# Interleaving of the first adaLN weight stream with the low-rank projection loads, with scratch placement and waits of the low phase

A Trainium2 kernel in raw Bass, reviewed for correctness before it was run.

## The reference

~~~python
import math
import jax
import jax.numpy as jnp
from jax import lax
import numpy as np
D_MODEL = 2048
BATCH = 1
SEQ = 256
DEPTH = 1
CHUNK = 64
EPS = 1e-5
SSD_EXPAND = 2
SSD_D_INNER = SSD_EXPAND * D_MODEL
SSD_HEAD_DIM = 64
SSD_HEADS = SSD_D_INNER // SSD_HEAD_DIM
SSD_GROUPS = 8
SSD_HEADS_PER_GROUP = SSD_HEADS // SSD_GROUPS
SSD_STATE = 128
SSD_CONV = 4
SSD_CONV_DIM = SSD_D_INNER + 2 * SSD_GROUPS * SSD_STATE
MLA_HEADS = 16
MLA_Q_RANK = 512
MLA_KV_RANK = 512
MLA_NOPE = 128
MLA_ROPE = 64
MLA_V = 128
MLA_QK = MLA_NOPE + MLA_ROPE
ROPE_THETA = 10000.0
Q_BLOCK = 128
N_BRANCH = 2
PEER_HEADS = 8
PEER_N_KEYS = 128
PEER_EXPERTS = PEER_N_KEYS * PEER_N_KEYS
PEER_TOPK = 16
PEER_D_KEY = 256
PEER_HALF = PEER_D_KEY // 2
PEER_TOKEN_BLOCK = 128
DEEPNORM_ALPHA = (2 * DEPTH) ** 0.25
DEEPNORM_BETA = (8 * DEPTH) ** -0.25
IN_WIDTHS = (SSD_D_INNER, SSD_CONV_DIM, SSD_HEADS, MLA_Q_RANK, MLA_KV_RANK, MLA_ROPE, N_BRANCH * D_MODEL)
IN_DIM = sum(IN_WIDTHS)
IN_OFFSETS = tuple(int(v) for v in np.cumsum(IN_WIDTHS)[:-1])
kernel_name = 'hybrid_ssd_mla_peer_chunk_causal'
def _normalize(x):
    xf = x.astype(jnp.float32)
    xc = xf - jnp.mean(xf, axis=-1, keepdims=True)
    return xc * lax.rsqrt(jnp.mean(xc * xc, axis=-1, keepdims=True) + EPS)
def layer_norm(x):
    return _normalize(x).astype(x.dtype)
def post_layer_norm(x, gain, bias):
    return (_normalize(x) * gain + bias).astype(x.dtype)
def rms_norm(x, gain):
    xf = x.astype(jnp.float32)
    y = xf * lax.rsqrt(jnp.mean(xf * xf, axis=-1, keepdims=True) + EPS)
    return (y * gain).astype(x.dtype)
def rope_tables(positions):
    inv_freq = ROPE_THETA ** (-jnp.arange(0, MLA_ROPE, 2, dtype=jnp.float32) / MLA_ROPE)
    ang = positions.astype(jnp.float32)[..., None] * inv_freq
    return jnp.cos(ang), jnp.sin(ang)
def apply_rope(x, cos, sin):
    x1, x2 = jnp.split(x.astype(jnp.float32), 2, axis=-1)
    return jnp.concatenate([x1 * cos - x2 * sin, x1 * sin + x2 * cos], axis=-1).astype(x.dtype)
def causal_depthwise_conv(x, w, bias):
    y = lax.conv_general_dilated(x, w.astype(x.dtype)[:, None, :], window_strides=(1,),
                                 padding=((SSD_CONV - 1, 0),),
                                 dimension_numbers=('NWC', 'WIO', 'NWC'),
                                 feature_group_count=x.shape[-1])
    return y + bias
def segsum_exp(a):
    cs = jnp.cumsum(a, axis=-1)
    diff = cs[..., :, None] - cs[..., None, :]
    n = a.shape[-1]
    mask = jnp.tril(jnp.ones((n, n), dtype=bool))
    return jnp.exp(jnp.where(mask, diff, -jnp.inf))
def ssd_chunked_scan(xs, dt, a, bm, cm):
    b, s = xs.shape[:2]
    nc = s // CHUNK
    g, hg, p, n = SSD_GROUPS, SSD_HEADS_PER_GROUP, SSD_HEAD_DIM, SSD_STATE
    xdt = (xs.astype(jnp.float32) * dt[..., None]).reshape(b, nc, CHUNK, g, hg, p)
    ad = (dt * a).reshape(b, nc, CHUNK, g, hg).transpose(0, 3, 4, 1, 2)
    bc = bm.astype(jnp.float32).reshape(b, nc, CHUNK, g, n)
    cc = cm.astype(jnp.float32).reshape(b, nc, CHUNK, g, n)
    a_cs = jnp.cumsum(ad, axis=-1)
    decay = segsum_exp(ad)
    cb = jnp.einsum('bclgn,bcsgn->bgcls', cc, bc)
    y_diag = jnp.einsum('bghcls,bcsghp->bclghp', cb[:, :, None] * decay, xdt)
    to_end = jnp.exp(a_cs[..., -1:] - a_cs).transpose(0, 3, 4, 1, 2)
    states = jnp.einsum('bclgn,bclghp->cbghpn', bc, xdt * to_end[..., None])
    chunk_decay = jnp.exp(a_cs[..., -1]).transpose(3, 0, 1, 2)
    def step(carry, inp):
        dec, st = inp
        return carry * dec[..., None, None] + st, carry
    init = jnp.zeros((b, g, hg, p, n), jnp.float32)
    _, prev = lax.scan(step, init, (chunk_decay, states))
    from_start = jnp.exp(a_cs).transpose(0, 3, 4, 1, 2)
    y_off = jnp.einsum('bclgn,cbghpn->bclghp', cc, prev) * from_start[..., None]
    return (y_diag + y_off).reshape(b, s, g * hg, p)
def ssd_branch(z, xbc, dt_raw, conv_w, conv_b, dt_bias, A_log, D_skip, norm_w, w_out):
    b, s, _ = z.shape
    xbc = jax.nn.silu(causal_depthwise_conv(xbc, conv_w, conv_b))
    xs, bm, cm = jnp.split(xbc, (SSD_D_INNER, SSD_D_INNER + SSD_GROUPS * SSD_STATE), axis=-1)
    xs = xs.reshape(b, s, SSD_HEADS, SSD_HEAD_DIM)
    bm = bm.reshape(b, s, SSD_GROUPS, SSD_STATE)
    cm = cm.reshape(b, s, SSD_GROUPS, SSD_STATE)
    dt = jax.nn.softplus(dt_raw.astype(jnp.float32) + dt_bias.astype(jnp.float32))
    a = -jnp.exp(A_log.astype(jnp.float32))
    y = ssd_chunked_scan(xs, dt, a, bm, cm) + xs.astype(jnp.float32) * D_skip.astype(jnp.float32)[:, None]
    yg = (y.reshape(b, s, SSD_D_INNER) * jax.nn.silu(z.astype(jnp.float32))).reshape(
        b, s, SSD_GROUPS, SSD_D_INNER // SSD_GROUPS)
    yg = yg * lax.rsqrt(jnp.mean(yg * yg, axis=-1, keepdims=True) + EPS)
    y = yg.reshape(b, s, SSD_D_INNER) * norm_w
    return jnp.dot(y.astype(z.dtype), w_out)
def chunk_causal_attention(q, k, v):
    b, s, nh, dqk = q.shape
    scale = dqk ** -0.5
    nblk = s // Q_BLOCK
    key_chunk = jnp.arange(s) // CHUNK
    q_blocks = q.reshape(b, nblk, Q_BLOCK, nh, dqk).transpose(1, 0, 2, 3, 4)
    def one_block(args):
        i, q_blk = args
        scores = jnp.einsum('bqhd,bkhd->bhqk', q_blk, k).astype(jnp.float32) * scale
        q_chunk = (i * Q_BLOCK + jnp.arange(Q_BLOCK)) // CHUNK
        mask = key_chunk[None, :] <= q_chunk[:, None]
        probs = jax.nn.softmax(jnp.where(mask, scores, -jnp.inf), axis=-1).astype(v.dtype)
        return jnp.einsum('bhqk,bkhd->bqhd', probs, v)
    out = lax.map(one_block, (jnp.arange(nblk), q_blocks))
    return out.transpose(1, 0, 2, 3, 4).reshape(b, s, nh, v.shape[-1])
def mla_branch(q_a, kv_a, k_r, cos, sin, q_norm_w, w_uq, kv_norm_w, w_ukv, w_o):
    b, s, _ = q_a.shape
    q = jnp.dot(rms_norm(q_a, q_norm_w), w_uq).reshape(b, s, MLA_HEADS, MLA_QK)
    q_nope, q_pe = jnp.split(q, (MLA_NOPE,), axis=-1)
    q_pe = apply_rope(q_pe, cos[:, :, None, :], sin[:, :, None, :])
    kv = jnp.dot(rms_norm(kv_a, kv_norm_w), w_ukv).reshape(b, s, MLA_HEADS, MLA_NOPE + MLA_V)
    k_nope, v = jnp.split(kv, (MLA_NOPE,), axis=-1)
    k_pe = apply_rope(k_r, cos, sin)
    qf = jnp.concatenate([q_nope, q_pe], axis=-1)
    kf = jnp.concatenate([k_nope, jnp.broadcast_to(k_pe[:, :, None, :], (b, s, MLA_HEADS, MLA_ROPE))], axis=-1)
    o = chunk_causal_attention(qf, kf, v)
    return jnp.dot(o.reshape(b, s, MLA_HEADS * MLA_V), w_o)
def peer_ffn(h, w_q, keys_1, keys_2, u_table, v_table):
    b, s, d = h.shape
    q = jnp.dot(h, w_q).reshape(b, s, PEER_HEADS, 2, PEER_HALF)
    s1 = jnp.einsum('bshd,kd->bshk', q[:, :, :, 0], keys_1)
    s2 = jnp.einsum('bshd,kd->bshk', q[:, :, :, 1], keys_2)
    v1, i1 = lax.top_k(s1, PEER_TOPK)
    v2, i2 = lax.top_k(s2, PEER_TOPK)
    n_cand = PEER_TOPK * PEER_TOPK
    cand_score = (v1[..., :, None] + v2[..., None, :]).reshape(b, s, PEER_HEADS, n_cand)
    cand_index = (i1[..., :, None] * PEER_N_KEYS + i2[..., None, :]).reshape(b, s, PEER_HEADS, n_cand)
    top_score, top_pos = lax.top_k(cand_score, PEER_TOPK)
    expert = jnp.take_along_axis(cand_index, top_pos, axis=-1)
    gate = jax.nn.softmax(top_score.astype(jnp.float32), axis=-1).astype(h.dtype)
    n_sel = PEER_HEADS * PEER_TOPK
    nb = (b * s) // PEER_TOKEN_BLOCK
    def block(args):
        h_blk, e_blk, g_blk = args
        u = jnp.take(u_table, e_blk, axis=0)
        act = jax.nn.gelu(jnp.einsum('td,ted->te', h_blk, u), approximate=False)
        v = jnp.take(v_table, e_blk, axis=0)
        return jnp.einsum('te,ted->td', g_blk * act, v)
    out = lax.map(block, (h.reshape(nb, PEER_TOKEN_BLOCK, d),
                          expert.reshape(nb, PEER_TOKEN_BLOCK, n_sel),
                          gate.reshape(nb, PEER_TOKEN_BLOCK, n_sel)))
    return out.reshape(b, s, d)
def hybrid_layer(x, c, cos, sin, w_ada, b_ada, w_in, b_gate, conv_w, conv_b, dt_bias, A_log, D_skip,
                 ssd_norm_w, w_ssd_out, q_norm_w, w_uq, kv_norm_w, w_ukv, w_mla_out, w_mix_out,
                 ln1_g, ln1_b, peer_w_q, peer_keys_1, peer_keys_2, peer_u, peer_v, ln2_g, ln2_b):
    b, s, d = x.shape
    ada = jnp.dot(jax.nn.silu(c), w_ada) + b_ada
    shift1, scale1, gate1, shift2, scale2, gate2 = jnp.split(ada[:, None, :], 6, axis=-1)
    h = layer_norm(x) * (1 + scale1) + shift1
    z, xbc, dt_raw, q_a, kv_a, k_r, g_logits = jnp.split(jnp.dot(h, w_in), IN_OFFSETS, axis=-1)
    y_ssd = ssd_branch(z, xbc, dt_raw, conv_w, conv_b, dt_bias, A_log, D_skip, ssd_norm_w, w_ssd_out)
    y_mla = mla_branch(q_a, kv_a, k_r, cos, sin, q_norm_w, w_uq, kv_norm_w, w_ukv, w_mla_out)
    g = jax.nn.sigmoid((g_logits + b_gate).astype(jnp.float32)).astype(x.dtype).reshape(b, s, N_BRANCH, d)
    mix = jnp.dot(g[:, :, 0] * y_ssd + g[:, :, 1] * y_mla, w_mix_out)
    x = post_layer_norm(DEEPNORM_ALPHA * x + (1 + gate1) * mix, ln1_g, ln1_b)
    h2 = layer_norm(x) * (1 + scale2) + shift2
    f = peer_ffn(h2, peer_w_q, peer_keys_1, peer_keys_2, peer_u, peer_v)
    return post_layer_norm(DEEPNORM_ALPHA * x + (1 + gate2) * f, ln2_g, ln2_b)
def setup_inputs(seed: int = 0) -> dict:
    key = jax.random.key(seed)
    ks = jax.random.split(key, 32)
    L = DEPTH
    f32 = jnp.float32
    def nrm(k, shape, scale):
        return jax.random.normal(k, shape, f32) * scale
    x = nrm(ks[0], (BATCH, SEQ, D_MODEL), 1.0)
    c = nrm(ks[1], (BATCH, D_MODEL), 1.0)
    offset = jax.random.randint(ks[2], (BATCH, 1), 0, 64, dtype=jnp.int32) * CHUNK
    positions = (offset + jnp.arange(SEQ, dtype=jnp.int32)[None, :]).astype(jnp.int32)
    w_ada = nrm(ks[3], (L, D_MODEL, 6 * D_MODEL), 0.25 * D_MODEL ** -0.5)
    b_ada = nrm(ks[4], (L, 6 * D_MODEL), 0.01)
    w_in = nrm(ks[5], (L, D_MODEL, IN_DIM), D_MODEL ** -0.5)
    b_gate = nrm(ks[6], (L, N_BRANCH * D_MODEL), 0.01)
    conv_w = jax.random.uniform(ks[7], (L, SSD_CONV, SSD_CONV_DIM), f32, -1.0, 1.0) * SSD_CONV ** -0.5
    conv_b = nrm(ks[8], (L, SSD_CONV_DIM), 0.01)
    dt0 = jnp.exp(jax.random.uniform(ks[9], (L, SSD_HEADS), f32, math.log(1e-3), math.log(1e-1)))
    dt_bias = dt0 + jnp.log(-jnp.expm1(-dt0))
    A_log = jnp.log(jax.random.uniform(ks[10], (L, SSD_HEADS), f32, 1.0, 16.0))
    D_skip = 1.0 + nrm(ks[11], (L, SSD_HEADS), 0.01)
    ssd_norm_w = 1.0 + nrm(ks[12], (L, SSD_D_INNER), 0.01)
    w_ssd_out = nrm(ks[13], (L, SSD_D_INNER, D_MODEL), SSD_D_INNER ** -0.5)
    q_norm_w = 1.0 + nrm(ks[14], (L, MLA_Q_RANK), 0.01)
    w_uq = nrm(ks[15], (L, MLA_Q_RANK, MLA_HEADS * MLA_QK), MLA_Q_RANK ** -0.5)
    kv_norm_w = 1.0 + nrm(ks[16], (L, MLA_KV_RANK), 0.01)
    w_ukv = nrm(ks[17], (L, MLA_KV_RANK, MLA_HEADS * (MLA_NOPE + MLA_V)), MLA_KV_RANK ** -0.5)
    w_mla_out = nrm(ks[18], (L, MLA_HEADS * MLA_V, D_MODEL), (MLA_HEADS * MLA_V) ** -0.5)
    w_mix_out = nrm(ks[19], (L, D_MODEL, D_MODEL), DEEPNORM_BETA * D_MODEL ** -0.5)
    ln1_g = 1.0 + nrm(ks[20], (L, D_MODEL), 0.01)
    ln1_b = nrm(ks[21], (L, D_MODEL), 0.01)
    peer_w_q = nrm(ks[22], (L, D_MODEL, PEER_HEADS * PEER_D_KEY), D_MODEL ** -0.5)
    peer_keys_1 = nrm(ks[23], (L, PEER_N_KEYS, PEER_HALF), PEER_HALF ** -0.5)
    peer_keys_2 = nrm(ks[24], (L, PEER_N_KEYS, PEER_HALF), PEER_HALF ** -0.5)
    peer_u = nrm(ks[25], (L, PEER_EXPERTS, D_MODEL), D_MODEL ** -0.5)
    peer_v = nrm(ks[26], (L, PEER_EXPERTS, D_MODEL), DEEPNORM_BETA)
    ln2_g = 1.0 + nrm(ks[27], (L, D_MODEL), 0.01)
    ln2_b = nrm(ks[28], (L, D_MODEL), 0.01)
    return {'x': x, 'c': c, 'positions': positions, 'w_ada': w_ada, 'b_ada': b_ada, 'w_in': w_in,
            'b_gate': b_gate, 'conv_w': conv_w, 'conv_b': conv_b, 'dt_bias': dt_bias, 'A_log': A_log,
            'D_skip': D_skip, 'ssd_norm_w': ssd_norm_w, 'w_ssd_out': w_ssd_out, 'q_norm_w': q_norm_w,
            'w_uq': w_uq, 'kv_norm_w': kv_norm_w, 'w_ukv': w_ukv, 'w_mla_out': w_mla_out,
            'w_mix_out': w_mix_out, 'ln1_g': ln1_g, 'ln1_b': ln1_b, 'peer_w_q': peer_w_q,
            'peer_keys_1': peer_keys_1, 'peer_keys_2': peer_keys_2, 'peer_u': peer_u, 'peer_v': peer_v,
            'ln2_g': ln2_g, 'ln2_b': ln2_b}
def reference(x, c, positions, w_ada, b_ada, w_in, b_gate, conv_w, conv_b, dt_bias, A_log, D_skip,
              ssd_norm_w, w_ssd_out, q_norm_w, w_uq, kv_norm_w, w_ukv, w_mla_out, w_mix_out,
              ln1_g, ln1_b, peer_w_q, peer_keys_1, peer_keys_2, peer_u, peer_v, ln2_g, ln2_b):
    cos, sin = rope_tables(positions)
    for l in range(DEPTH):
        x = hybrid_layer(x, c, cos, sin, w_ada[l], b_ada[l], w_in[l], b_gate[l], conv_w[l], conv_b[l],
                         dt_bias[l], A_log[l], D_skip[l], ssd_norm_w[l], w_ssd_out[l], q_norm_w[l],
                         w_uq[l], kv_norm_w[l], w_ukv[l], w_mla_out[l], w_mix_out[l], ln1_g[l], ln1_b[l],
                         peer_w_q[l], peer_keys_1[l], peer_keys_2[l], peer_u[l], peer_v[l],
                         ln2_g[l], ln2_b[l])
    return x
_drawn_inputs = setup_inputs
def setup_inputs(seed=0):
    import zlib
    import numpy as np
    out = dict(_drawn_inputs(seed))
    spreads = {}
    factors = {'b_gate': 7.424,
     'conv_b': 2.674,
     'D_skip': 11.486,
     'ssd_norm_w': 11.697,
     'q_norm_w': 8.0,
     'kv_norm_w': 7.633,
     'ln2_g': 32.173,
     'ln2_b': 30.903}
    for name, (base, spread) in spreads.items():
        noise = np.random.default_rng([zlib.crc32(name.encode()), seed]).standard_normal(out[name].shape)
        drawn = base * np.exp(spread * noise) if base else spread * noise
        out[name] = jnp.asarray(drawn.astype(out[name].dtype))
    for name, factor in factors.items():
        out[name] = (out[name] * factor).astype(out[name].dtype)
    return out
~~~

## The kernel before

This version deadlocked:

~~~text
DeadlockException: Deadlock detected!
simulate(): machine quiescent with 44 timeline(s) still parked — deadlock:
  core 0 I-12536: parked on SemWait { wait: SyncWait { sync_type: semaphore, id: 105, ant_name: Some("lo_ready"), wait_mode: sem_ge_imm, wait_value: Some(5), wait_reg: None }, receive_overhead_ns: 8 }
  core 0 I-1379: parked on DeviceAcquire { device: Engine { engine: PE, component: WAIT_STAGE }, role: OTHER, parts: DeviceParts { mask: 65535, mode: 0 } }
  core 0 I-1379: parked on SemWait { wait: SyncWait { sync_type: semaphore, id: 105, ant_name: Some("lo_ready"), wait_mode: sem_ge_imm, wait_value: Some(5), wait_reg: None }, receive_overhead_ns: 29 }
  core 0 I-1380: parked on DeviceAcquire { device: Engine { engine: PE, component: WAIT_STAGE }, role: OTHER, parts: DeviceParts { mask: 65535, mode: 0 } }
  core 0 I-1381: parked on DeviceAcquire { device: Engine { engine: PE, component: WAIT_STAGE }, role: OTHER, parts: DeviceParts { mask: 65535, mode: 0 } }
  core 0 I-1382: parked on DeviceAcquire { device: Engine { engine: PE, component: WAIT_STAGE }, role: OTHER, parts: DeviceParts { mask: 65535, mode: 0 } }
  core 0 I-1383: parked on DeviceAcquire { device: Engine { engine: PE, component: WAIT_STAGE }, role: OTHER, parts: DeviceParts { mask: 65535, mode: 0 } }
  core 0 I-1384: parked on DeviceAcquire { device: Engine { engine: PE, component: WAIT_STAGE }, role: OTHER, parts: DeviceParts { mask: 65535, mode: 0 } }
[cut]
~~~

Parts that the change does not touch are left out, as marked.

~~~python
import math
from contextlib import ExitStack
import numpy as np
import concourse.bass as bass
from concourse import mybir
F32 = mybir.dt.float32
F32R = mybir.dt.float32r
U32 = mybir.dt.uint32
I32 = mybir.dt.int32
ALU = mybir.AluOpType
ACT = mybir.ActivationFunctionType
AX_X = mybir.AxisListType.X
ds = bass.ds
P = 128
D = 2048
SEQ = 256
BLK = SEQ // P
DC = D // P
EPS = 1e-5
SSD_IN = 2 * D
HEADS = 64
HD = 64
GROUPS = 8
HG = HEADS // GROUPS
CONV_DIM = SSD_IN + 2 * GROUPS * P
CT = CONV_DIM // P
MLA_HEADS = 16
RANK = 512
RC = RANK // P
NOPE, ROPE, MV = 128, 64, 128
PEER_HEADS, KEYS, TOPK = 8, 128, 16
ALPHA = 2 ** 0.25
SCALE = (NOPE + ROPE) ** -0.5
W = 512
SBUF_START = 16384 - 32
QH, KVH = NOPE + ROPE, NOPE + MV
COL_Z = 0
COL_X = SSD_IN
COL_B = COL_X + SSD_IN
COL_C = COL_B + GROUPS * P
COL_DT = SSD_IN + CONV_DIM
COL_QA = COL_DT + HEADS
COL_KVA = COL_QA + RANK
COL_KR = COL_KVA + RANK
COL_G = COL_KR + ROPE
COL_END = COL_G + 2 * D
S_Z, S_X, S_LOW, S_G = 0, 8, 16, 18
C_ID, C_UP, C_ST, C_ONE, C_MK, C_MQ, C_IOTA, C_FREQ = 0, 128, 256, 384, 512, 768, 896, 912
C_EPS = 944
C_ALL = 945
COLS_T1, COLS_T2 = 120, 248
PC_CW = (0, 48, COLS_T1, COLS_T1 + 48)
PC_C, PC_QN, PC_KVN = 96, 112, 116
PC_NW, PC_CB, PC_BG, PC_ADA = COLS_T1 + 96, COLS_T2, COLS_T2 + 48, COLS_T2 + 80
COLS_ALL = 360
U_LOW = 0
U_ATT, N_ATT = 10, 8
U_MLA, N_MLA = 42, 8
U_SSD, N_SSD = 58, 20
U_G0, N_G0 = 138, 8
U_SO, N_SO = 154, 16
U_MIX, N_MIX = 186, 8
U_WQ, N_WQ = 202, 8
U_END = 218
ADA1, ADA_MLA, ADA_SSD, ADA_ALL = 8, 4, 8, 16
QUARTERS, ADA_V = 4, 7
# ... lines 67 to 95 left out
def build(nc, a, out, stop="all"):
    ctx = ExitStack()
    with ctx:
        KB = 1024
# ... lines 100 to 107 left out
        def sem(name):
            return ctx.enter_context(nc.semaphore(name))
# ... lines 110 to 123 left out
        st = sm("st", [P, 64])
        acc = sm("acc", [P, 2, W])
        bn = acc[:, 1, 0:48].rearrange("p (b k n) -> p b k n", k=4, n=6)
        ident = con[:, C_ID:C_ID + P]
        upper = con[:, C_UP:C_UP + P]
        strict = con[:, C_ST:C_ST + P]
        raw = at("raw", 14 * KB, [P, 4, 4, W])
        whi = at("whi", 46 * KB, [P, 2, 4, W], F32R)
        wlo = at("wlo", 62 * KB, [P, 2, 4, W], F32R)
        h_hi = at("h_hi", 78 * KB, [P, DC, SEQ], F32R)
        h_lo = at("h_lo", 94 * KB, [P, DC, SEQ], F32R)
        adabc = at("adabc", 78 * KB, [P, 4, D])
        gate1, shift2, scale2, gate2 = (adabc[:, j, :] for j in range(4))
        premix = at("premix", 110 * KB, [P, DC, SEQ])
        h2 = at("h2", 110 * KB, [P, BLK, D])
        x_in = at("x_in", 126 * KB, [P, BLK, D])
        xnT = at("xnT", 142 * KB, [P, DC, SEQ])
        oT = at("oT", 126 * KB, [P, DC, SEQ])
        cqT_hi = at("cqT_hi", 142 * KB, [P, RC, SEQ], F32R)
        cqT_lo = at("cqT_lo", 146 * KB, [P, RC, SEQ], F32R)
        ckT_hi = at("ckT_hi", 150 * KB, [P, RC, SEQ], F32R)
        ckT_lo = at("ckT_lo", 154 * KB, [P, RC, SEQ], F32R)
        yT = at("yT", 126 * KB, [P, 2 * DC, SEQ])
        yT_lo = at("yT_lo", 126 * KB, [P, 2 * DC, SEQ], F32R)
        mx_hi = at("mx_hi", 126 * KB, [P, DC, SEQ], F32R)
        mx_lo = at("mx_lo", 142 * KB, [P, DC, SEQ], F32R)
        h2_hi = at("h2_hi", 126 * KB, [P, DC, SEQ], F32R)
        h2_lo = at("h2_lo", 142 * KB, [P, DC, SEQ], F32R)
        ada_in = at("ada_in", 174 * KB, [P, 4, 4, W])
        ada1_acc = at("ada1_acc", 110 * KB, [P, 2, 2 * W])
        ada2_in = at("ada2_in", 190 * KB, [P, 4, 2, W])
        adarow = at("adarow", 206 * KB, [1, W])
        rows = at("rows", 158 * KB, [P, 3, P])
        krows = at("krows", 160 * KB, [P, 2, KEYS])
        posi = at("posi", 161 * KB, [P, BLK], I32)
        posf = at("posf", 161 * KB + 32, [P, BLK])
        ang = at("ang", 161 * KB + 64, [P, BLK, 32])
        turn = at("turn", 161 * KB + 512, [P, BLK, 32])
        angs = at("angs", 162 * KB, [P, 2, BLK, 32])
        cn = at("cn", 158 * KB, [P, BLK, RANK])
        junk = at("junk", 162 * KB, [P, RANK])
        sp = [at(f"sp{j}", 166 * KB + 512 * j, [P, BLK, HEADS]) for j in range(6)]
        krt = at("krt", 170 * KB, [P, BLK, ROPE])
        krs = at("krs", 170 * KB + 512, [P, BLK, ROPE])
        dk = at("dk", 172 * KB, [64, 2, SEQ])
        kpe2 = at("kpe2", 171 * KB, [P, BLK, 2, ROPE])
        qn = at("qn", 158 * KB, [P, 4, SEQ])
        kn = at("kn", 162 * KB, [P, 4, SEQ])
        vt = at("vt", 166 * KB, [P, BLK, 4 * MV])
        qr = at("qr", 170 * KB, [P, BLK, 4, ROPE])
        qrt = at("qrt", 172 * KB, [P, BLK, 4, ROPE])
        qrs = at("qrs", 174 * KB, [P, BLK, 4, ROPE])
        qpeT = at("qpeT", 176 * KB, [P, 2, SEQ])
        probs = at("probs", 178 * KB, [P, 4, 3 * P])
        pT = at("pT", 184 * KB, [P, 4, 3 * P])
        kpeT = at("kpeT", 125 * KB, [P, SEQ])
        oT_hi = at("oT_hi", 158 * KB, [P, DC, SEQ], F32R)
        oT_lo = at("oT_lo", 174 * KB, [P, DC, SEQ], F32R)
        xc = at("xc", 158 * KB, [P, 4, SEQ])
        bcT = at("bcT", 162 * KB, [P, 2, SEQ])
        x_tok = at("x_tok", 164 * KB, [P, BLK, W])
        xdt = at("xdt", 168 * KB, [P, BLK, W])
        xend = at("xend", 172 * KB, [P, W])
        zs = at("zs", 174 * KB, [P, BLK, W])
        yg = at("yg", 178 * KB, [P, BLK, W])
        rad = at("rad", 182 * KB, [P, 2, 4, P])
        mt = at("mt", 186 * KB, [P, BLK, HG, P])
        cbm = at("cbm", 194 * KB, [P, 3, P])
        yjunk = at("yjunk", 196 * KB, [P, W])
        g0 = at("g0", 192 * KB, [P, DC, SEQ])
        yT_hi = at("yT_hi", 158 * KB, [P, 2 * DC, SEQ], F32R)
        gtmp = at("gtmp", 190 * KB, [P, W])
        x1 = at("x1", 158 * KB, [P, BLK, D])
        ln1 = at("ln1", 174 * KB, [P, 2, D])
        mtmp = at("mtmp", 190 * KB, [P, W])
        ln2_junk = at("ln2_junk", 126 * KB, [P, D])
        qT = at("qT", 192 * KB, [P, DC, SEQ])
        ln2 = at("ln2", 174 * KB, [P, 2, D])
        ROWS = 8
# ... lines 203 to 227 left out
        ps = ctx.enter_context(nc.psum_tensor("ps", [P, 2, 2, W], F32))
        aux = ctx.enter_context(nc.psum_tensor("aux", [P, 4, W], F32))
# ... lines 230 to 232 left out
        hi_ready = sem("hi_ready")
        lo_ready = sem("lo_ready")
        pe_used = sem("pe_used")
        params_in = sem("params_in")
# ... lines 237 to 265 left out
        cn_hi_ready = sem("cn_hi_ready")
        cn_split = sem("cn_split")
        sp_x = sem("sp_x")
        sp_e = sem("sp_e")
# ... lines 270 to 350 left out
        probe_done = sem("probe_done")
        def unit(name, u, kcs=4):
            return a[name][ds(u * P, P), :].rearrange("p (kc n) -> p kc n", kc=kcs)
        ada_rows = nc.dram_tensor("ada_rows", (1, ADA_ALL * W), F32, kind="Internal").ap()
        order = ["setup", "low", "att", "mla", "ssd", "g0", "so", "mix", "h2", "wq", "all"]
        upto = order.index(stop)
        def on(phase):
            return order.index(phase) <= upto
        last_unit = {"setup": U_LOW, "low": U_ATT, "att": U_MLA, "mla": U_SSD, "ssd": U_G0, "g0": U_SO,
                     "so": U_MIX, "mix": U_WQ, "h2": U_WQ, "wq": U_END, "all": U_END}[stop]
        def full_count(base, j, i, per):
            return 16 * ((base + j) // 4 + 1) + i * (16 * (per // 4))
        block = ctx.enter_context(nc.Block())
        @block.sync
        def _(sp_):
            def load(base, j, i, per, src):
                n = base + j
                sp_.wait_ge(lo_ready, i * per + (n + 1))
                sp_.sem_inc(held, 1)
                kcs, width = src.shape[1:]
                dst = raw[:, n % 4, :, 0:width] if kcs == 4 else \
                    raw[:, n % 4].rearrange("p a b -> p (a b)")[:, 0:kcs * width].rearrange(
                        "p (kc n) -> p kc n", kc=kcs)
                sp_.dma_start(dst, src).then_inc(raw_full[n % 4], 16)
            def small_in(dst, src):
                sp_.dma_start(dst, src).then_inc(params_in, 16)
            small_in(con[:, :], a["consts"])
            for b in range(BLK):
                sp_.dma_start(x_in[:, b, :], a["x"][0, b * P:(b + 1) * P, :]).then_inc(x_loaded, 16)
            def ada1_chunk(q, j):
                n = 8 * q + j
                if n >= 4:
                    q0, j0 = divmod(n - 4, 8)
                    if j0 < ADA_V:
                        sp_.wait_ge(ada_used, q0 * ADA_V + j0 + 1)
                    else:
                        sp_.wait_ge(ada_pe_used, q0 * (8 - ADA_V) + j0 - ADA_V + 1)
                sp_.dma_start(ada_in[:, n % 4], unit("p_ada1", n)).then_inc(ada_full[n % 4], 16)
            for q in range(QUARTERS):
                for j in range(8):
                    ada1_chunk(q, j)
                if q:
                    for s in range(2):
                        load(U_LOW, 2 * (q - 1) + s, 0, 0, unit("p_in", S_LOW * 4 + 4 * s + q - 1))
            if on("low"):
                for s in range(2):
                    load(U_LOW, 6 + s, 0, 0, unit("p_in", S_LOW * 4 + 4 * s + 3))
                for k in range(2):
                    load(U_LOW, 8 + k, 0, 0, unit("p_dk", k, DC))
            if on("att"):
                with sp_.Fori(0, 4) as i:
                    for k in range(2):
                        load(U_ATT, k, i, N_ATT, unit("p_uq", i * 2 + k))
                    for k in range(2):
                        load(U_ATT, 2 + k, i, N_ATT, unit("p_ukv", i * 2 + k))
                    for q in range(4):
                        load(U_ATT, 4 + q, i, N_ATT, unit("p_in", i * 4 + ((S_G + 4) * 4 + q)))
            if on("mla"):
                with sp_.Fori(0, 2) as i:
                    for u in range(8):
                        load(U_MLA, u, i, N_MLA, unit("p_mo", i * 8 + u))
            if on("ssd"):
                with sp_.Fori(0, 4) as i:
                    for g in range(2):
                        for q in range(4):
                            load(U_SSD, 10 * g + q, i, N_SSD, unit("p_in", i * 8 + ((S_X + g) * 4 + q)))
                        for k in range(2):
                            load(U_SSD, 10 * g + 4 + k, i, N_SSD, unit("p_bc", i * 2 + (GROUPS * k + g), DC))
                        for q in range(4):
                            load(U_SSD, 10 * g + 6 + q, i, N_SSD, unit("p_in", i * 8 + ((S_Z + g) * 4 + q)))
            if on("g0"):
                with sp_.Fori(0, 2) as i:
                    for u in range(8):
                        load(U_G0, u, i, N_G0, unit("p_in", i * 8 + (S_G * 4 + u)))
            if on("so"):
                with sp_.Fori(0, 2) as i:
                    for u in range(16):
                        load(U_SO, u, i, N_SO, unit("p_so", i * 16 + u))
            if on("mix"):
                with sp_.Fori(0, 2) as i:
                    for u in range(8):
                        load(U_MIX, u, i, N_MIX, unit("p_mix", i * 8 + u))
            if on("wq"):
                with sp_.Fori(0, 2) as i:
                    for u in range(8):
                        load(U_WQ, u, i, N_WQ, unit("p_pq", i * 8 + u))
            if not on("wq"):
                for k in range(2):
                    load(last_unit, k, 0, 0, unit("p_in", k))
            if on("all"):
                for b in range(BLK):
# ... lines 442 to 445 left out
        def _(pe):
            mm = nc.tensor.matmul
            def wait_unit(base, j, i, per):
                pe.wait_ge(lo_ready, i * per + (base + j + 5))
            def token_unit(base, j, i, per, x_hi, x_lo, k0, klast, outs, width=W, kcs=4, used=True):
                wait_unit(base, j, i, per)
# ... lines 452 to 465 left out
            def channel_unit(base, j, i, per, x_hi, x_lo, k0, klast, tiles, kcs=4, used=True, width=P):
# ... lines 467 to 472 left out
                for kc in range(kcs):
                    k = k0 + kc
                    for o, c, first in tiles:
                        wh, wl = hi[:, kc, c:c + width], lo[:, kc, c:c + width]
                        mm(o, wh, x_hi[:, k, :], start=(k == 0 and first), stop=False, skip_group_check=True)
                        mm(o, wh, x_lo[:, k, :], start=False, stop=False, skip_group_check=True)
                        last = mm(o, wl, x_hi[:, k, :], start=False, stop=(k == klast), skip_group_check=True)
# ... lines 480 to 494 left out
            def ada1_rest(q):
                for j in range(ADA_V, 8):
                    n = 8 * q + j
                    pe.wait_ge(ada_full[n % 4], 16 * (n // 4 + 1))
                    for kc in range(2):
                        for t in range(8):
                            c = t * P
                            last = mm(ada_sum[:, 8 * q + t:8 * q + t + 1],
                                      ada_in[:, n % 4].rearrange("p a b -> p (a b)")[:, 2 * W * kc + c:2 * W * kc + c + P],
                                      csil[:, 2 * j + kc:2 * j + kc + 1], start=(j == ADA_V and kc == 0 and t == 0),
                                      stop=False, skip_group_check=True)
                    last.then_inc(ada_pe_used, 1)
# ... lines 507 to 512 left out
            pe.wait_ge(x_normed, BLK)
            pe.wait_ge(cols_ready, 2)
            for r in range(4):
                if r >= 2:
                    pe.wait_ge(xT_ready, r - 1)
                for k in range(4):
                    for b in range(BLK):
                        last = nc.tensor.transpose(
                            ps[:, r % 2, k // 2, (k % 2) * SEQ + b * P:(k % 2) * SEQ + b * P + P],
                            x_in[:, b, (4 * r + k) * P:(4 * r + k) * P + P], ident)
                last.then_inc(x_turned, 1)
            pe.wait_ge(c_ready, 1)
            ada1_rest(0)
            ada1_sums(0)
            def sum_slab(bank, k, slab):
                pe.wait_ge(acc_ready, QUARTERS + 1 + slab)
                mm(bank[0:1, :], con[:, C_ONE:C_ONE + 1], acc[:, k, :], start=True, stop=True).then_inc(acc_summed, 1)
            if on("low"):
                def turn_cn(s):
                    pe.wait_ge(cn_ready, s + 1)
                    for t in range(RC):
                        for b in range(BLK):
                            last = nc.tensor.transpose(
                                aux[:, 2 * s + t // 2, (t % 2) * SEQ + b * P:(t % 2) * SEQ + b * P + P],
                                cn[:, b, t * P:t * P + P], ident)
                    last.then_inc(cn_turned, 1)
                for q in range(QUARTERS):
                    pe.wait_ge(h_ready, q + 1)
                    for s in range(2):
                        token_unit(U_LOW, 2 * q + s, 0, 0, h_hi, h_lo, 4 * q, DC - 1,
                                   [ps[:, s, b, :] for b in range(BLK)])
                    if q + 1 < QUARTERS:
                        ada1_rest(q + 1)
                        ada1_sums(q + 1)
                for k in range(2):
                    channel_unit(U_LOW, 8 + k, 0, 0, h_hi, h_lo, 0, DC - 1,
                                 [(ps[0:64, 0, k, 0:SEQ], 0, True)], kcs=DC, width=64)
                    turn_cn(k)
                for k in range(2):
                    pe.wait_ge(dk_copied, k + 1)
                    for b in range(BLK):
                        last = nc.tensor.transpose(aux[:, b, 64 * k:64 * k + 64], dk[:, k, b * P:b * P + P],
                                                   ident[0:64, 0:64])
                    last.then_inc(dk_turned, 1)
                pe.wait_ge(kpe_ready, 1)
                for b in range(BLK):
                    last = nc.tensor.transpose(aux[:, 3, b * P:b * P + P],
                                               kpe2[:, b, :, :].rearrange("p a b -> p (a b)"), ident)
                last.then_inc(kpe_turned, 1)
            if on("att"):
                pe.wait_ge(cn_split, 2)
                pe.wait_ge(kpe_read, 1)
                with pe.Fori(0, 4) as i:
                    for k in range(2):
                        if k == 1:
                            pe.wait_ge(row_ready, i + 1)
                        channel_unit(U_ATT, k, i, N_ATT, cqT_hi, cqT_lo, 0, RC - 1,
                                     [(ps[:, 1, k, e * SEQ:e * SEQ + SEQ], e * QH, e == 0) for e in range(2)], used=False)
                        if k == 0:
                            pe.wait_ge(b_free, i + 1)
                        n = (U_ATT + k) % 2
                        rope = [w[:, n, :, 0:2 * QH].rearrange("p kc (e m) -> p kc e m", e=2)[:, :, :, NOPE:QH]
                                for w in (whi, wlo)]
                        for b in range(BLK):
                            o = ps[:, 0, 0, b * 256 + k * P:b * 256 + k * P + P]
                            t = slice(b * P, b * P + P)
                            for kc in range(RC):
                                mm(o, cqT_hi[:, kc, t], rope[0][:, kc], start=(kc == 0), stop=False)
                                mm(o, cqT_lo[:, kc, t], rope[0][:, kc], start=False, stop=False)
                                last = mm(o, cqT_hi[:, kc, t], rope[1][:, kc], start=False, stop=(kc == RC - 1))
                        last.then_inc(pe_used, 1)
                    for k in range(2):
                        channel_unit(U_ATT, 2 + k, i, N_ATT, ckT_hi, ckT_lo, 0, RC - 1,
                                     [(aux[:, 2 + k, e * SEQ:e * SEQ + SEQ], e * KVH, e == 0) for e in range(2)],
                                     used=False)
                        n = (U_ATT + 2 + k) % 2
                        val = [w[:, n, :, :].rearrange("p kc (e m) -> p kc e m", e=2)[:, :, :, NOPE:KVH]
# ... lines 590 to 650 left out
            if on("ssd"):
                def ssd_pair(i, first):
                    for g in range(2):
# ... lines 654 to 662 left out
                        for q in range(4):
                            channel_unit(U_SSD, u + q, i, N_SSD, h_hi, h_lo, 4 * q, DC - 1, slab_tiles(bx))
                            if q == 2:
                                pe.wait_ge(row_ready, grp + (ADA_SSD + 1))
                                if not (first and g == 0):
                                    turn_y(grp)
                                log_decays((0, 1))
# ... lines 670 to 676 left out
                        pe.wait_ge(silu_done, grp * 5 + 4)
                        if not (first and g == 0):
                            pe.wait_ge(yt_stored, grp)
                        for t in range(4):
# ... lines 681 to 737 left out
            if on("wq"):
# ... lines 739 to 749 left out
                for s in range(4):
                    for q in range(4):
                        if s == 0:
                            pe.wait_ge(h2_split, BLK * max(2, q + 1))
                        channel_unit(U_WQ, 4 * s + q, 0, 0, h2_hi, h2_lo, 4 * q, DC - 1, slab_tiles(s % 2))
                        if s and q == 1:
                            scores(s - 1)
                scores(3)
        @block.scalar
        def _(act):
            F = nc.scalar.activation
            S = Steps(act, act_step)
# ... lines 762 to 809 left out
            for q in range(QUARTERS):
                act.wait_ge(h_full, q + 1)
                F(h_hi[:, 4 * q:4 * q + 4, :], xnT[:, 4 * q:4 * q + 4, :], ACT.Copy).then_inc(h_hi_ready, 1)
                for s in range(2):
                    hi(U_LOW, 2 * q + s, 0, 0)
            if on("low"):
                def sumsq(s):
# ... lines 817 to 823 left out
                def split_cn(s, norm_col, dst):
                    act.wait_ge(cn_turned, s + 1)
                    for t in range(RC):
                        F(dst[:, t, :], auxf[:, 1024 * s + t * SEQ:1024 * s + (t + 1) * SEQ], ACT.Copy,
                          scale=cols[:, norm_col + t:norm_col + t + 1]).then_inc(cn_hi_ready, 1)
                slab_done(U_LOW, 6, 0, 0)
                sumsq(0)
                hi_flat(U_LOW, 8, 0, 0, DC * 64)
                slab_done(U_LOW, 7, 0, 0)
                sumsq(1)
                hi_flat(U_LOW, 9, 0, 0, DC * 64)
                act.wait_ge(angles_ready, 1)
                for k, tab_ in enumerate((sin2, cos2)):
                    for e in range(2):
                        F(tab_[:, :, 32 * e:32 * e + 32], angs[:, k], ACT.Sin).then_inc(sines_ready, 1)
                split_cn(0, PC_QN, cqT_hi)
                for k in range(2):
                    slab_done(U_LOW, 8 + k, 0, 0)
                    F(dk[:, k, :], ps[0:64, 0, k, 0:SEQ], ACT.Copy).then_inc(dk_copied, 1)
                    hi(U_ATT, k, 0, 0)
# ... lines 844 to 914 left out
            if on("ssd"):
                def ssd_pair(i, first):
                    for g in range(2):
# ... lines 918 to 924 left out
                        for k in (2, 3, 4):
                            hi(U_SSD, u + k, i, N_SSD)
                            if k == 3 and not (first and g == 0):
                                ada2_store(grp + ADA_SSD - 1)
                        if not (first and g == 0):
                            store_y(grp, grp * 4 - 4)
                        decays((0, 1))
# ... lines 932 to 1006 left out
            if on("wq"):
# ... lines 1008 to 1011 left out
                for s in range(4):
                    for q in range(4):
                        if U_WQ + 4 * s + q + 2 < U_END:
                            hi(U_WQ, 4 * s + q + 2, 0, 0)
                        if s and q == 2:
                            score_out(s - 1)
                    slab_done(U_WQ, 4 * s + 3, 0, 0)
# ... lines 1019 to 1021 left out
            if on("all"):
                act.wait_ge(score_v, 4)
                act.wait_ge(score_a, 4)
                for b in range(BLK):
# ... lines 1026 to 1034 left out
                    def pair(i, last_one):
                        for k in range(2):
                            act.wait_ge(row_used, i * (4 * TOPK) + (ROWS + (PEER_HEADS * b + k) * 2 * TOPK + TOPK))
                            F(gel[:, k, :], dots[:, k, :], ACT.Gelu).then_inc(gelu_ready, 1)
                            if not (last_one and k == 1):
                                gate(i * 2 + (PEER_HEADS * b + k + 2), 1 - k)
                    with act.Fori(0, 4 - b) as i:
# ... lines 1042 to 1046 left out
        def _(dve):
            V = nc.vector
            S = Steps(dve, dve_step)
            link = S.link
            def lo(base, j, i, per, cols_=W):
                n = base + j
                dve.wait_ge(hi_ready, i * per + (n + 1))
                V.tensor_tensor(wlo[:, n % 2, :, 0:cols_], raw[:, n % 4, :, 0:cols_],
                                whi[:, n % 2, :, 0:cols_].bitcast(F32), ALU.subtract).then_inc(lo_ready, 1)
            def lo_flat(base, j, i, per, count):
                n = base + j
                dve.wait_ge(hi_ready, i * per + (n + 1))
                flat = lambda w: w.rearrange("p a b -> p (a b)")[:, 0:count]
                V.tensor_tensor(flat(wlo[:, n % 2]), flat(raw[:, n % 4]), flat(whi[:, n % 2]).bitcast(F32),
                                ALU.subtract).then_inc(lo_ready, 1)
            def slab_done(base, j, i, per):
                dve.wait_ge(pe_used, i * per + (base + j + 3))
# ... lines 1064 to 1072 left out
            def normalise(dst, src, number):
# ... lines 1074 to 1076 left out
                return V.tensor_scalar(dst, src, st[:, 44:45], st[:, 46:47], ALU.subtract, ALU.mult)
            dve.sem_inc(lo_ready, 4)
            dve.sem_inc(ada2_used, 4)
            dve.sem_inc(ada3_used, 2)
# ... lines 1081 to 1120 left out
            def h_quarter(q):
# ... lines 1122 to 1134 left out
                for s in range(2):
                    lo(U_LOW, 2 * q + s, 0, 0)
            dve.wait_ge(x_loaded, 16 * BLK)
            for b in range(BLK):
# ... lines 1139 to 1153 left out
            for k in range(2):
# ... lines 1155 to 1158 left out
                for c in (c1, c2, c3):
                    link(V.scalar_tensor_tensor(angs[:, k], turn[:, :, :], -c, src[:, :, :] if src is ang else src,
                                                ALU.mult, ALU.add))
                    src = angs[:, k]
                link(V.tensor_scalar(angs[:, k], angs[:, k], k * math.pi / 2, 3.1415925, ALU.add, ALU.min))
                last = V.tensor_scalar(angs[:, k], angs[:, k], -3.1415925, None, ALU.max)
                S.step(last) if k == 0 else last.then_inc(angles_ready, 1)
            def ada2(slab, q, in_ssd=False):
# ... lines 1167 to 1183 left out
            if on("low"):
# ... lines 1185 to 1192 left out
                def split_cn(s, norm_col, dst_hi, dst_lo):
                    for t in range(RC):
                        dve.wait_ge(cn_hi_ready, RC * s + (t | 1) + 1)
                        last = V.scalar_tensor_tensor(
                            dst_lo[:, t, :], auxf[:, 1024 * s + t * SEQ:1024 * s + (t + 1) * SEQ],
                            cols[:, norm_col + t:norm_col + t + 1], dst_hi[:, t, :].bitcast(F32),
                            ALU.mult, ALU.subtract)
                        S.step(last) if t < RC - 1 else last.then_inc(cn_split, 1)
                slab_done(U_LOW, 6, 0, 0)
                rms(0)
                lo_flat(U_LOW, 8, 0, 0, DC * 64)
                lo_flat(U_LOW, 9, 0, 0, DC * 64)
                slab_done(U_LOW, 7, 0, 0)
                rms(1)
                split_cn(0, PC_QN, cqT_hi, cqT_lo)
# ... lines 1208 to 1308 left out
            if on("ssd"):
                SSD_STEPS = 25 + DC - 1
# ... lines 1311 to 1452 left out
            if on("wq"):
                NEG = -3.0e38
# ... lines 1455 to 1498 left out
                for s in range(4):
                    for q in range(4):
                        if U_WQ + 4 * s + q + 2 < U_END:
                            lo(U_WQ, 4 * s + q + 2, 0, 0)
                        if s and q == 2:
                            score_out(s - 1)
                        if (s, q) == (2, 0):
# ... lines 1506 to 1515 left out
            if on("all"):
                dve.wait_ge(ln2_in, 32)
                dve.wait_ge(qT_a, 4)
                for b in range(BLK):
# ... lines 1520 to 1523 left out
                    def pair(i, last_one, i_sem):
                        for k in range(2):
                            r0 = base + k * 2 * TOPK
                            for e in range(TOPK):
# ... lines 1528 to 1530 left out
                                last.then_inc(row_used, 1)
                            if not (last_one and k == 1):
                                top_sides(i * 2 + (PEER_HEADS * b + k + 1))
                                top_pairs(1 - k)
# ... lines 1535 to 1537 left out
                            dve.wait_ge(gelu_ready, i_sem * 2 + (PEER_HEADS * b + k + 1))
                            link(V.scalar_tensor_tensor(wgt[:, k, :], gel[:, k, :], st[:, 48 + k:49 + k],
                                                        gex[:, k, :], ALU.mult, ALU.mult))
                            for e in range(TOPK):
                                row = use_row(r0 + TOPK, e, i_sem)
                                if e:
                                    dve.wait_ge(row_used, i_sem * (4 * TOPK) + (ROWS + r0 + TOPK + e))
                                V.scalar_tensor_tensor(psf, row, wgt[:, k, e:e + 1], psf, ALU.mult, ALU.add)\
                                    .then_inc(row_used, 1)
                    with dve.Fori(0, 4 - b) as i:
                        S.enter(i, 2 * 30)
                        pair(i, False, i)
                    S.leave(4 - b)
                    if b:
                        pair(3, True, 3)
                    dve.wait_ge(row_used, ROWS + base + PEER_HEADS * 2 * TOPK)
                    if b:
                        dve.wait_ge(out_done, 16)
                    link(V.scalar_tensor_tensor(fin[:, :], gate2, 1.0, psf, ALU.add, ALU.mult))
                    link(V.scalar_tensor_tensor(fin[:, :], x1[:, b, :], ALPHA, fin[:, :], ALU.mult, ALU.add))
                    link(normalise(fin[:, :], fin[:, :], 17 + b))
                    link(V.tensor_tensor(fin[:, :], fin[:, :], ln2[:, 0, :], ALU.mult))
                    V.tensor_tensor(fin[:, :], fin[:, :], ln2[:, 1, :], ALU.add).then_inc(fin_ready, 1)
        @block.gpsimd
        def _(pool):
            G = nc.gpsimd
            S = Steps(pool, pool_step)
            def ada2(slab, q, in_ssd=False):
                for e in range(2):
                    j = 2 * q + e
                    if in_ssd:
                        pool.wait_ge(ada3_used, (slab - ADA_SSD) * 8 + (j + 1))
                    else:
                        pool.wait_ge(ada2_used, slab * 8 + (j + 1))
                    G.dma_start(ada2_in[:, 2 + e if in_ssd else j % 4],
                                unit("p_ada", slab * 4 + q)[:, 2 * e:2 * e + 2, :])\
                        .then_inc(ada3_full[e] if in_ssd else ada2_full[j % 4], 16)
            if on("att"):
                pool.wait_ge(lo_ready, 5)
                with pool.Fori(0, 8 if on("mla") else 4) as i:
                    for q in range(4):
                        ada2(i, q)
            if on("ssd"):
                pool.wait_ge(ada2_used, 4 + 8 * ADA_SSD)
                pool.wait_ge(decay_ready, 1)
                pool.wait_ge(params_in, 16 * 18)
                pool.wait_ge(pe_used, U_SSD + 2)
                with pool.Fori(0, 4) as i:
                    S.enter(i, 4)
                    for g in range(2):
                        grp = i * 2 + g
                        ada2(grp + ADA_SSD, 0, True)
                        hd = i * 2 * HG + g * HG
                        for k in range(4):
                            if k == 2:
                                ada2(grp + ADA_SSD, 1, True)
                            pool.wait_ge(diff_done, grp * 4 + (k + 1))
                            G.tensor_tensor(rad[:, k % 2, :, :], upper.unsqueeze(1).broadcast_to([P, 4, P]),
                                            adt[:, k // 2, ds(hd + 4 * (k % 2), 4)].unsqueeze(2).broadcast_to([P, 4, P]),
                                            ALU.mult).then_inc(rad_ready, 1)
                        ada2(grp + ADA_SSD, 2, True)
                        pool.wait_ge(xt_ready, grp + 1)
                        v3 = lambda t: t.rearrange("p (h d) -> p h d", d=HD)
                        per_head = lambda t: t.unsqueeze(2).broadcast_to([P, HG, HD])
                        for b in range(BLK):
                            S.step(G.tensor_tensor(v3(xdt[:, b, :]), v3(x_tok[:, b, :]),
                                                   per_head(dtv[:, b, ds(hd, HG)]), ALU.mult))
                        S.wait()
                        G.tensor_tensor(v3(xend[:, :]), v3(xdt[:, 0, :]), per_head(toend[:, ds(hd, HG)]), ALU.mult)\
                            .then_inc(xdt_ready, 1)
                        for b in range(BLK):
                            last = G.tensor_tensor(v3(x_tok[:, b, :]), v3(x_tok[:, b, :]),
                                                   per_head(dskip[:, ds(hd, HG)]), ALU.mult)
                            if b:
                                last.then_inc(xskip_ready, 1)
                        ada2(grp + ADA_SSD, 3, True)
                S.leave(4)
            if on("mix"):
                pool.wait_ge(pe_used, U_SO + 2)
                pool.wait_ge(row_stored, 16 * (ADA_ALL + 1))
                for k in range(4):
                    G.dma_start(adabc[:, k, :], ada_rows[:, k * D:(k + 1) * D].broadcast_to([P, D]))\
                        .then_inc(ada_in_ready, 16)
                pool.wait_ge(premix_ready, 8)
                for b in range(BLK):
                    G.dma_start(x1[:, b, :], a["x"][0, b * P:(b + 1) * P, :]).then_inc(res_in, 16)
                for k, n in enumerate(("ln1_g", "ln1_b")):
                    G.dma_start(ln1[:, k, :], a[n].broadcast_to([P, D])).then_inc(res_in, 16)
            if on("h2"):
                pool.wait_ge(ada_in_ready, 16 * 4)
                G.tensor_scalar(scale2, scale2, 1.0, None, ALU.add).then_inc(scale_plus, 1)
            if on("all"):
                pool.wait_ge(h2_ready, BLK)
                for k, n in enumerate(("ln2_g", "ln2_b")):
                    G.dma_start(ln2[:, k, :], a[n].broadcast_to([P, D])).then_inc(ln2_in, 16)
                for b in range(BLK):
                    base = b * PEER_HEADS * 2 * TOPK
                    def pair(i):
                        for k in range(2):
                            pool.wait_ge(expert_ready, i * 2 + (PEER_HEADS * b + k + 1))
                            for s, table in enumerate(("peer_u", "peer_v")):
                                for e in range(TOPK):
                                    r = base + (2 * k + s) * TOPK + e
                                    if b == 0 and r in (0, 1):
                                        pool.wait_ge(lo_ready, U_END + 3 + r)
                                    if b == 0 and r == 4:
                                        pool.wait_ge(pe_used, U_END + 2)
                                    pool.wait_ge(row_used, i * (4 * TOPK) + (r + 1))
                                    pool.sem_inc(held, 1)
                                    G.indirect_dma_start(
                                        out=rrow[:, r % ROWS, :], out_offset=None, in_=a[table][0],
                                        in_offset=bass.IndirectOffsetOnAxis(ap=eid[:, k, e:e + 1], axis=0))\
                                        .then_inc(row_full[r % ROWS], 16)
                    with pool.Fori(0, 4) as i:
                        pair(i)
    return nc
INPUTS = ("x", "c", "positions", "b_ada", "b_gate", "conv_w", "conv_b", "dt_bias", "A_log", "D_skip",
# ... lines 1655 to 1660 left out
def weights(inputs):
# ... lines 1662 to 1666 left out
    first = w["w_ada"][:, :2 * D].reshape(D, 2, QUARTERS, W).transpose(0, 2, 1, 3).reshape(D, 2 * D)
    return {"p_ada1": packed(first, 2 * W, 2), "p_ada": packed(w["w_ada"][:, 2 * D:]), "p_in": packed(wide), "p_bc": packed(w_in[:, COL_B:COL_DT], P, DC),
            "p_dk": packed(narrow, 64, DC), "p_uq": packed(w["w_uq"], 2 * QH), "p_ukv": packed(w["w_ukv"], 2 * KVH),
            "p_so": packed(w["w_ssd_out"]), "p_mo": packed(w["w_mla_out"]), "p_mix": packed(w["w_mix_out"]),
            "p_pq": packed(w["peer_w_q"])}
def kernel(**inputs):
# ... lines 1673 to 1677 left out
    for name, x in laid.items():
        arrays[f"in_{name}"] = x
        aps[name] = nc.dram_tensor(f"in_{name}", x.shape, mybir.dt.from_np(x.dtype), kind="ExternalInput").ap()
    out = nc.dram_tensor("out", (1, SEQ, D), F32, kind="ExternalOutput").ap()
# ... lines 1682 to 1685 left out
~~~

## The change

The first modulation matrix is streamed in four quarters, so the low-rank projection can start on a quarter of `h` while the next quarter's columns are still arriving. The change issues each pair of low-rank weight units right after the first chunk of the next quarter, so those units no longer queue behind chunks that depend on them. It also gives the rotary angles their own scratch, makes the tensor engine wait for the first latent split before reusing its PSUM banks, and starts the second modulation stream only once the first stream's buffer is free.

~~~diff
--- before.py
+++ after.py
@@ -158,9 +158,9 @@
         posi = at("posi", 161 * KB, [P, BLK], I32)
         posf = at("posf", 161 * KB + 32, [P, BLK])
         ang = at("ang", 161 * KB + 64, [P, BLK, 32])
         turn = at("turn", 161 * KB + 512, [P, BLK, 32])
-        angs = at("angs", 162 * KB, [P, 2, BLK, 32])
+        angs = at("angs", 169 * KB, [P, 2, BLK, 32])
         cn = at("cn", 158 * KB, [P, BLK, RANK])
         junk = at("junk", 162 * KB, [P, RANK])
         sp = [at(f"sp{j}", 166 * KB + 512 * j, [P, BLK, HEADS]) for j in range(6)]
         krt = at("krt", 170 * KB, [P, BLK, ROPE])
@@ -388,11 +388,11 @@
                 sp_.dma_start(ada_in[:, n % 4], unit("p_ada1", n)).then_inc(ada_full[n % 4], 16)
             for q in range(QUARTERS):
                 for j in range(8):
                     ada1_chunk(q, j)
-                if q:
-                    for s in range(2):
-                        load(U_LOW, 2 * (q - 1) + s, 0, 0, unit("p_in", S_LOW * 4 + 4 * s + q - 1))
+                    if q and j == 0:
+                        for s in range(2):
+                            load(U_LOW, 2 * (q - 1) + s, 0, 0, unit("p_in", S_LOW * 4 + 4 * s + q - 1))
             if on("low"):
                 for s in range(2):
                     load(U_LOW, 6 + s, 0, 0, unit("p_in", S_LOW * 4 + 4 * s + 3))
                 for k in range(2):
@@ -547,8 +547,9 @@
                 for k in range(2):
                     channel_unit(U_LOW, 8 + k, 0, 0, h_hi, h_lo, 0, DC - 1,
                                  [(ps[0:64, 0, k, 0:SEQ], 0, True)], kcs=DC, width=64)
                     turn_cn(k)
+                pe.wait_ge(cn_split, 1)
                 for k in range(2):
                     pe.wait_ge(dk_copied, k + 1)
                     for b in range(BLK):
                         last = nc.tensor.transpose(aux[:, b, 64 * k:64 * k + 64], dk[:, k, b * P:b * P + P],
@@ -1572,9 +1573,9 @@
                     G.dma_start(ada2_in[:, 2 + e if in_ssd else j % 4],
                                 unit("p_ada", slab * 4 + q)[:, 2 * e:2 * e + 2, :])\
                         .then_inc(ada3_full[e] if in_ssd else ada2_full[j % 4], 16)
             if on("att"):
-                pool.wait_ge(lo_ready, 5)
+                pool.wait_ge(lo_ready, 4 + 7)
                 with pool.Fori(0, 8 if on("mla") else 4) as i:
                     for q in range(4):
                         ada2(i, q)
             if on("ssd"):
~~~

## The check

The check is the build for the chip, then a run in the instruction-level simulator with its race detector on. The run must end, and the outputs must be finite and agree with the reference within bounds. The ways it can end:

A. it passes
B. a data race: two accesses to the same memory (SBUF, PSUM or DRAM) that nothing orders, a PSUM bank conflict among them
C. a semaphore race: a wait that different increments can meet, or an increment or clear that is not ordered with a wait and can change what the wait sees
D. deadlock or hang: instructions wait on each other for ever, whether the build finds the cycle, the simulator stops, or the run times out
E. NaN or inf turns up in an output or on the way
F. wrong values: finite, but they differ from the reference by more than the check allows
G. a read of memory that was never written or still holds another tile's data, or an access out of bounds
H. the build refuses the kernel: no space, an operand or instruction that the hardware rules do not allow, or a check of the builder such as low-precision accumulation
I. the chip stops the program with an error

## The review, before the run

**Load order on the sync queue (highest risk).** The old order issued units 0 and 1 after chunk 15. Chunk 15 reuses the slot of chunk 11 and waits `ada_used >= 11`. The reported PE wait of `lo_ready >= 5` fits the vector engine sitting in quarter 0, waiting for unit 0, before it touches chunk 11.

In the new order, tripped by hand:
- q=1: chunk 8 waits `ada_used >= 5`, which quarter 0 supplies. Units 0 and 1 then need `lo_ready >= 1, 2`, and the initial increment of 4 covers both. Chunk 11 waits `ada_pe_used >= 1`, from `ada1_rest(0)`, which needs no low unit. Chunk 12 needs `ada_used >= 8`, reachable once quarter 0 ends.
- q=2: chunk 16 needs `ada_used >= 12`, inside quarter 1's vector work and before its `lo`. Units 2 and 3 need `lo_ready >= 3, 4`. Chunk 19 needs `ada_pe_used >= 2`, and PE reaches `ada1_rest(1)` after units 0 and 1.
- q=3: chunk 24 needs `ada_used >= 19`. Units 4 and 5 need `lo_ready >= 5, 6`, from quarter 0. Chunk 28 needs 22, after quarter 2, whose units are already issued.
- Units 6 and 7 follow chunk 31 (`ada_used >= 25`) and need `lo_ready >= 7, 8`. Units 8 and 9 need 9 and 10, and quarter 2 ends at 10.

No cycle remains here. Unit numbers, source slabs and raw slots still match `token_unit(U_LOW, 2 * q + s, ...)`.

**`ada2_in` over `ada_in`.** `ada_in` spans 174–206 KB and `ada2_in` spans 190–206 KB, which is slots 2 and 3. The last users are chunk 30 (vector) and chunk 31 (PE). `pool.wait_ge(lo_ready, 4 + 7)` is met only by the vector engine's `lo` of unit 6. That comes after its quarter 3 reads, and after PE's `ada1_rest(3)` if `h_quarter` waits for the column sums. Only the vector engine increments `lo_ready`, so the threshold has one meaning. Nothing up to unit 6 needs the pool.

**`angs`.** At 162 KB it lay under `junk`, which ACT writes in `sumsq` before the Sin reads. At 169 KB it takes 512 bytes. `sp5` ends at exactly 169 KB and `krt` starts at 170 KB. `vt` (166–170 KB) reuses the bytes only in the attention phase, after the Sin outputs have been consumed.

**`aux` banks 0 and 1.** `turn_cn(0)` fills them, and ACT and then the vector engine read them. `dk_copied` orders only ACT's reads. `pe.wait_ge(cn_split, 1)` adds the vector reads: the increment is on `t = 3`, after `cn_hi_ready >= 4`.

The new wait closes no loop. `split_cn(0)` needs `cn_turned >= 1`, which PE raises before unit 9. ACT issues `hi_flat(9)` before `split_cn(0)`, and the vector engine issues `lo_flat(9)` before its own split. `rms(1)` also precedes that split, so `turn_cn(1)` can run.

**`ps` reuse.** Units 8 and 9 write banks of `ps[0:64, 0, ...]`. Their `lo_ready` waits follow `sumsq(0)` and `rms(0)`, the readers of that slab. The `(t | 1) + 1` count keeps ACT and the vector engine out of one bank together.

**Accumulation flags.** `ada1_rest` starts only its first column. The Trainium skill's page "PSUM — Partial Sum Buffer" says such a start clears written bits over the bank, so later columns overwrite. Slab accumulation is safe if `ada_sum` lies in `aux`, away from the four `ps` banks.

**Shapes and numerics.** The arithmetic is untouched. `p_ada1` units hold 2 × 1024 columns, matching the `2 * W * kc + c` indexing.

**Least trust.** The low-phase tail on shared `aux` banks and the single `cn` buffer:
- `rms(1)` must wait for `turn_cn(0)`.
- The kpe transpose into `aux[:, 3]` relies on `kpe_ready` following `split_cn(1)`.
- Readers of the first `dk` transpose must not overlap the second in the same bank.

Those lines are left out and no run reached them, so a data race there is the main alternative.

A 0.52, B 0.19, C 0.04, D 0.10, E 0.02, F 0.07, G 0.04, H 0.01, I 0.01

Forecast: A

## The result

The version passed the check. It also gave the right result on a Trainium2 chip.

## Why

**Load order against chunk reuse.** This is the point on which the earlier version most likely stalled. Sync issues everything in code order.

In the earlier version, chunk 15 (slot 3, last held by chunk 11) comes before the loads of units 0 and 1. Its wait is `sp_.wait_ge(ada_used, q0 * ADA_V + j0 + 1)` with q0 = 1 and j0 = 3, so 11. Seven increments belong to quarter 0, and the eleventh comes when the vector engine consumes chunk 11.

On the vector engine, the `lo` of units 0 and 1 sits in `h_quarter(0)`, ahead of chunk 11. That `lo` waits for `hi_ready`, ACT's `hi` waits for unit 0, and unit 0's load stands behind chunk 15 on sync. PE then waits at `wait_unit` for `lo_ready >= 5`, which the log prints. The log is cut before any line for sync or the vector engine, and the chunk reads are in lines left out, so this cycle is inferred. It does fit the printed wait.

With `if q and j == 0`, each pair of units is issued after chunk 8, 16 or 24.
- Those chunks need `ada_used` of 5, 12 and 19, all within the previous quarter's seven.
- Chunks 15, 23 and 31 need 11, 18 and 25, four more than quarters 0, 1 and 2 supply. The pair that ends each of those quarters is by then already issued.
- Chunks 11, 19 and 27 need `ada_pe_used` of 1, 2 and 3. PE supplies these from `ada1_rest` of quarters 0, 1 and 2, none of which needs a later unit.

Any position up to j == 6 keeps this property by the same count. At j == 7, the earlier version's position, the pair stands behind chunk 15.

**Second stream over the first.** `ada2_in` at 190 KB covers slots 2 and 3 of `ada_in` (174–206 KB). `pool.wait_ge(lo_ready, 4 + 7)` opens at the `lo` of unit 6, in quarter 3. That `lo` needs `hi_ready >= 7`, and ACT reaches `hi` for unit 6 only after `act.wait_ge(h_full, q + 1)` with q = 3.

The old value of 5 opens after unit 0, when chunks such as 11, 30 and 31 still had to pass through those slots. A value of 10 would open at the end of quarter 2, also too early. Neither was run with the new load order.

**`angs`.** It takes 512 bytes. At 162 KB it lay inside `junk`. At 169 KB it begins where `sp5` ends and stops before `krt` at 170 KB. ACT calls `sumsq(0)` and `sumsq(1)` before its Sin reads. If `sumsq` writes `junk`, which its left-out body would show, the old place put those writes over the angles or in a race with them.

**`aux` banks 0 and 1.** `turn_cn(0)` fills them, and both ACT and the vector engine read them in `split_cn(0)`. ACT raises `dk_copied` after its own split, so that semaphore says nothing of the vector reads. `pe.wait_ge(cn_split, 1)` adds them, since the vector engine raises it on its last tile.

The wait closes no loop. Before its `split_cn(0)` the vector engine has done `lo_flat` 8 and 9 and `rms(1)`, so PE can pass unit 9 and `turn_cn(1)` before it reaches this wait.

**Not settled.** The earlier version stopped at the deadlock, so no run shows that the move of `angs`, the later pool wait and the added `cn_split` wait were each needed. The order of `kpe_ready` after the second split, of `rms(1)` after `turn_cn(0)`, and the place of `ada_sum` are in left-out lines. The pass shows no fault from them, not how they are arranged.

## On a chip

A simulator pass leaves open timing on the real engines. The chip run gave the right result, which shows only that timing did not spoil that run.

## The review in hindsight

The forecast was right. The step that decided it was the trip-by-trip count of sync's waits: "Chunk 12 needs `ada_used >= 8`, reachable once quarter 0 ends", with like checks at chunks 16, 19, 24 and 28; chunks 15 and 23, whose waits stand behind the vector engine's `lo` of a pair, were not written out. It set the position of each load against the vector engine's need for it, the point where the earlier version most likely fails.

The second useful step was to turn `4 + 7` into the `lo` of unit 6 and ask whether both readers of the shared 190–206 KB had finished by then. The review left this conditional, "if `h_quarter` waits for the column sums", which was fair, since that code is left out. It could have leaned more on the printed `act.wait_ge(h_full, q + 1)`, which places unit 6's `hi` behind `h_full >= 4`.

It kept 0.19 for a data race, chiefly in the low-phase tail. The lines that order that tail are left out, so the doubt was reasonable. No real flaw shows in the argument.

## What to carry to other kernels

When one in-order queue carries two streams, write out for each transfer the semaphore value it waits for and which consumer step supplies it; a transfer that this step needs must stand ahead of the wait. When a gate protects a region that a new stream will overwrite, translate its number into the exact instruction that raises it, and check that every earlier access to every overlapping slot is ordered to finish before that instruction raises it. When a PSUM bank has two reading engines, a semaphore from one of them does not by itself order the other's reads.
